# A change to a kernel

A Trainium2 kernel in Tile. Each change is traced through the code before it is run; then its result is given, and at the end why.

## The inputs

From the reference program:

~~~python
D_MODEL = 1024
BATCH = 1
SEQ = 512
DEPTH = 1
MIX_WIDTH = D_MODEL
ATTN_WIDTH = MIX_WIDTH // 2
SSM_WIDTH = MIX_WIDTH - ATTN_WIDTH
HEAD_DIM = 64
N_HEADS = ATTN_WIDTH // HEAD_DIM
DILATED_BRANCHES = ((128, 1), (512, 4), (2048, 16))
BLOCK = 128
SSM_GROUP = 16
N_SSM_GROUPS = SSM_WIDTH // SSM_GROUP
STATE_DIM = 64
D_FF = 2816
IN_WIDTH = 3 * ATTN_WIDTH + SSM_WIDTH
NORM_EPS = 1e-6
DT_MIN = 1e-3
DT_MAX = 1e-1
kernel_name = "hybrid_dilated_alibi_attn_s5_macaron_layer"
_drawn_inputs = setup_inputs
def setup_inputs(seed: int = 0) -> dict:
    key = jax.random.key(seed)
    ks = jax.random.split(key, 24)
    f32 = jnp.float32
    L = DEPTH
    def nrm(k, shape, scale):
        return jax.random.normal(k, shape, f32) * scale
    def gain(k):
        return 1.0 + 0.05 * jax.random.normal(k, (L, D_MODEL), f32)
    n_idx = jnp.arange(STATE_DIM, dtype=f32)
    a_re = -0.5 + 0.01 * jax.random.normal(ks[9], (L, N_SSM_GROUPS, STATE_DIM), f32)
    a_im = math.pi * n_idx + 0.01 * jax.random.normal(ks[10], (L, N_SSM_GROUPS, STATE_DIM), f32)
    log_dt = jax.random.uniform(ks[11], (L, N_SSM_GROUPS), f32,
                                math.log(DT_MIN), math.log(DT_MAX))
    return {
        "x": jax.random.normal(ks[0], (BATCH, SEQ, D_MODEL), f32),
        "ffn1_pre_g": gain(ks[1]),
        "ffn1_w_in": nrm(ks[2], (L, D_MODEL, 2 * D_FF), D_MODEL ** -0.5),
        "ffn1_w_out": nrm(ks[3], (L, D_FF, D_MODEL), D_FF ** -0.5),
        "ffn1_post_g": gain(ks[4]),
        "mix_pre_g": gain(ks[5]),
        "w_mix_in": nrm(ks[6], (L, D_MODEL, IN_WIDTH), D_MODEL ** -0.5),
        "a_re": a_re,
        "a_im": a_im,
        "log_dt": log_dt,
        "b_re": nrm(ks[12], (L, N_SSM_GROUPS, STATE_DIM, SSM_GROUP), (2 * SSM_GROUP) ** -0.5),
        "b_im": nrm(ks[13], (L, N_SSM_GROUPS, STATE_DIM, SSM_GROUP), (2 * SSM_GROUP) ** -0.5),
        "c_re": nrm(ks[14], (L, N_SSM_GROUPS, SSM_GROUP, STATE_DIM), (2 * STATE_DIM) ** -0.5),
        "c_im": nrm(ks[15], (L, N_SSM_GROUPS, SSM_GROUP, STATE_DIM), (2 * STATE_DIM) ** -0.5),
        "d_skip": nrm(ks[16], (L, SSM_WIDTH), 1.0),
        "w_glu": nrm(ks[17], (L, SSM_WIDTH, SSM_WIDTH), SSM_WIDTH ** -0.5),
        "b_glu": nrm(ks[18], (L, SSM_WIDTH), 0.01),
        "w_mix_out": nrm(ks[19], (L, MIX_WIDTH, D_MODEL), MIX_WIDTH ** -0.5),
        "mix_post_g": gain(ks[20]),
        "ffn2_pre_g": gain(ks[21]),
        "ffn2_w_in": nrm(ks[22], (L, D_MODEL, 2 * D_FF), D_MODEL ** -0.5),
        "ffn2_w_out": nrm(ks[23], (L, D_FF, D_MODEL), D_FF ** -0.5),
        "ffn2_post_g": gain(ks[7]),
    }
def setup_inputs(seed=0):
    import zlib
    import numpy as np
    out = dict(_drawn_inputs(seed))
    spreads = {}
    factors = {'a_re': 64.0,
     'b_re': 2.797,
     'b_im': 2.776,
     'c_re': 2.782,
     'c_im': 2.766,
     'b_glu': 23.458,
     'ffn2_post_g': 3.628}
    for name, (base, spread) in spreads.items():
        noise = np.random.default_rng([zlib.crc32(name.encode()), seed]).standard_normal(out[name].shape)
        drawn = base * np.exp(spread * noise) if base else spread * noise
        out[name] = __import__('jax').numpy.asarray(drawn.astype(out[name].dtype))
    for name, factor in factors.items():
        out[name] = (out[name] * factor).astype(out[name].dtype)
    return out
~~~

## The kernel

This version passes the check below. Parts that the changes do not touch are left out, as marked.

~~~python
import math
from contextlib import ExitStack
import concourse.bass as bass
import concourse.tile as tile
from concourse import mybir
from concourse.masks import make_identity
F32 = mybir.dt.float32
F32R = mybir.dt.float32r
I32 = mybir.dt.int32
AF = mybir.ActivationFunctionType
ALU = mybir.AluOpType
AX = mybir.AxisListType
PSUM = bass.MemoryType.PSUM
DRAM = bass.MemoryType.DRAM
P = 128
S = 512
D = 1024
KD = D // P
FF = 2816
NF = FF // P
FMAIN = ((0, 7), (7, 7), (14, 4))
NT = 4
FLAST = ((0, 6), (6, 6), (12, 6))
QOFF = (0, 128, 384, 768, 1280)
RING = 8
HT = S // 2
H = 8
E = 64
NP = 16
T = 4
NCH = S // T
SC = 8
SI = NCH // SC
EPS = 1e-6
BIG = 1e30
class Layer:
    def __init__(self, ctx, tc, a):
        self.tc, self.nc, self.a = tc, tc.nc, a
        pool = lambda n, b, **k: ctx.enter_context(tc.tile_pool(name=n, bufs=b, **k))
        self.cst = pool("cst", 1)
        self.big = pool("big", 6)
        self.wp = pool("wp", 2)
        self.tp = pool("tp", 4)
# ... lines 44 to 47 left out
        self.ident = self.cst.tile([P, P], F32, name="ident")
        make_identity(nc, self.ident)
        self.ones = self.cst.tile([P, 2], F32, name="ones")
        nc.vector.memset(self.ones, 1.0)
        self.mhalf = self.cst.tile([P, 4], F32, name="mhalf")
        nc.scalar.activation(out=self.mhalf, in_=self.ones[:, :1].to_broadcast([P, 4]), func=AF.Copy, scale=-0.5)
        self.mone = self.cst.tile([P, 4], F32, name="mone")
        nc.vector.memset(self.mone, -1.0)
        self.sm = self.cst.tile([P, 52], F32, name="sm")
        self.gh = self.cst.tile([P, 52], F32, name="gh")
    def g(self, i, k, half=False):
        return (self.gh if half else self.sm)[:, 8 * i + k:8 * i + k + 1]
    def b16(self, name, dt=F32):
        return self.big.tile([P, KD, S], dt, name=name, tag="b16")
    def ktiles(self, name, dt=F32):
        t = self.b16(name, dt)
        f = lambda k: t[:, k]
        f.pair = lambda s: t[:, s]
        return f
    def bank(self, name):
        return self.ps.tile([P, S], F32, name=name, tag="bank")
    def tmp(self, name, dt=F32):
        return self.tp.tile([P, S], dt, name=name, tag="tmp")
    def wtiles(self, n, into=None):
        raw = self.wp.tile([P, 1024], F32, name="wraw", tag="wraw", bufs=3)
        if into is None:
            into = [self.wp.tile([P, 1024], F32R, name=t, tag=t, bufs=4) for t in ("whi", "wlo")]
        return [t[:, :n] for t in (raw, *into)]
    def wsplit(self, raw, hi, lo, pool=False, fix=lambda i: i):
        fix(self.nc.scalar.copy(out=hi, in_=raw))
        eng = self.nc.gpsimd if pool else self.nc.vector
        fix(eng.tensor_tensor(out=lo, in0=raw, in1=hi.bitcast(F32), op=ALU.subtract))
    def load(self, src, shape, into=None, pool=False):
        raw, hi, lo = self.wtiles(shape[0] * shape[1], into)
        self.nc.sync.dma_start(out=raw, in_=src)
        self.wsplit(raw, hi, lo, pool)
        v = lambda t: t.rearrange("p (k m) -> p k m", m=shape[1])
        return v(hi), v(lo)
    def tail_weights(self, pool):
        self.tw = [pool.tile([P, KD * NT * P], F32R, name="tw", tag=f"tw{i}", bufs=1) for i in range(2)]
    def load_tail(self, src, c, pool):
        sl = slice(c * 2 * NT * P, (c + 1) * 2 * NT * P)
        self.load(src[c], (2 * NT, P), [t[:, sl] for t in self.tw], pool)
    def fix(self, i):
        return self.tc.keep_in_program_order(i)
    def dma(self, **k):
        return self.fix(self.nc.sync.dma_start(**k))
    def mm(self, *a, fixed=True, **k):
        i = self.nc.tensor.matmul(*a, **k)
        if fixed:
            self.fix(i)
    def mm3(self, out, lh, ll, rh, rl, first, last, fixed=True):
        self.mm(out, lhsT=lh, rhs=rh, start=first, stop=False, fixed=fixed)
        self.mm(out, lhsT=lh, rhs=rl, start=False, stop=False, fixed=fixed)
        self.mm(out, lhsT=ll, rhs=rh, start=False, stop=last, fixed=fixed)
    def mmk(self, o, w, xh, xl, fixed=True, hooks={}):
        for k in range(KD):
            self.mm3(o, w[0][:, k], w[1][:, k], xh(k), xl(k), k == 0, k == KD - 1, fixed)
            if k in hooks:
                hooks[k]()
    def split(self, hi, lo, src, scale=None, fix=lambda i: i):
        nc = self.nc
        if scale is None:
            nc.scalar.copy(out=hi, in_=src)
            nc.vector.tensor_tensor(out=lo, in0=src, in1=hi.bitcast(F32), op=ALU.subtract)
        else:
            fix(nc.scalar.activation(out=hi, in_=src, func=AF.Copy, scale=scale))
            fix(nc.vector.scalar_tensor_tensor(out=lo, in0=src, scalar=scale, in1=hi.bitcast(F32),
                                               op0=ALU.mult, op1=ALU.subtract))
    def sq_acc(self, acc, src, first, eng=None, fix=lambda i: i):
        nc = self.nc
        t = acc
        if not first:
            t = self.tmp("sq")[:, :src.shape[-1]]
        fix(nc.scalar.activation(out=t, in_=src, func=AF.Square))
        if not first:
            i = (eng or nc.vector).tensor_tensor(out=acc, in0=acc, in1=t, op=ALU.add)
            if eng is nc.gpsimd:
                self.fix(i)
    def fold(self, acc, eng, fix):
        fix(eng.tensor_tensor(out=acc[:, :HT], in0=acc[:, :HT], in1=acc[:, HT:], op=ALU.add))
    def rstd(self, acc, y4, r, h0=0, h1=4, folded=False):
# ... lines 130 to 132 left out
        def sums(more=(), fix=lambda i: i, fixp=None):
# ... lines 134 to 141 left out
            v = self.sp.tile([P, 4], F32, name="nv", tag="nv")[:, :n]
# ... lines 143 to 145 left out
        def spread(fix=lambda i: i):
            rp = self.bank("rp")
            for b in range(n):
                self.mm(rp[:, b * P:(b + 1) * P], lhsT=y[:, b:b + 1].to_broadcast([P, P]),
                        rhs=self.ident, start=True, stop=True)
            if r is not None:
                fix(nc.scalar.copy(out=r[:, h0 * P:h1 * P], in_=rp[:, :n * P]))
            return rp[:, :n * P]
        return sums, spread
    def rtiles(self):
        return (self.cst.tile([P, 4], F32, name="r4", tag="r4", bufs=2),
                self.cst.tile([P, S], F32, name="rs", tag="rstd", bufs=2))
    def acct(self):
        return self.cst.tile([P, S], F32, name="acc", tag="acc", bufs=3)
# ... lines 160 to 163 left out
        self.xh, self.xl = self.ktiles("xh", F32R), self.ktiles("xl", F32R)
# ... lines 165 to 206 left out
        r4, r = self.rtiles()
        return o, r4, r, self.rstd(acc, r4, r)
    def boundary(self, y, tail, ipost, half, inext, chunks):
        nc = self.nc
        w = [self.load(c, (KD, P), pool=i % 2 == 1) for i, c in enumerate(chunks)]
        tw = [t.rearrange("p (m k j) -> p m k j", k=NT, j=P) for t in self.tw]
        hs = [slice(0, HT), slice(HT, S)]
        xh, xl = self.ktiles("xh", F32R), self.ktiles("xl", F32R)
        acc2 = self.acct()
        n4, nr = self.rtiles()
        o = [self.bank("first") for _ in w]
        p4 = self.sp.tile([P, 4], F32, name="p4", tag="p4")
        bank, acc = [None], [self.acct(), self.acct()]
# ... lines 220 to 222 left out
        def product(h, m):
            if m % 2 == 0 or m == 7:
                bank[0] = self.bank("yt").rearrange("p (m t) -> p m t", m=2)
            b = bank[0][:, m % 2 if m < 6 else 0]
            for k in range(NT):
                th, tl = tail(k)
                self.mm3(b, tw[0][:, m, k], tw[1][:, m, k], th[:, hs[h]], tl[:, hs[h]], k == 0, k == NT - 1)
            return bank[0]
        def gather(h, m, n, b, fix=lambda i: i):
            ym = y.pair(slice(m, m + n))[:, :, hs[h]]
            fix(nc.vector.tensor_tensor(out=ym, in0=b[:, :n], in1=ym, op=ALU.add))
        def squares(h, m, n, eng, fix=lambda i: i):
            m2 = slice(m % 2, m % 2 + n)
            t = (acc[h] if m == 0 else self.tmp("sq")).rearrange("p (m t) -> p m t", m=2)[:, m2]
            fix(nc.scalar.activation(out=t, in_=y.pair(slice(m, m + n))[:, :, hs[h]], func=AF.Square))
            if m and eng:
                ac = acc[h].rearrange("p (m t) -> p m t", m=2)[:, m2]
                (fix if eng is V else fx)(eng.tensor_tensor(out=ac, in0=ac, in1=t, op=ALU.add))
            return t.rearrange("p m t -> p (m t)")
        def prep(h, k, fix=lambda i: i):
            t = y(k)[:, hs[h]]
            xk = self.x(k)[:, hs[h]]
            fix(nc.vector.scalar_tensor_tensor(out=t, in0=t, scalar=self.g(ipost, k, half), in1=rr[h],
                                               op0=ALU.mult, op1=ALU.mult))
            fix(nc.vector.tensor_tensor(out=xk, in0=t, in1=xk, op=ALU.add))
            self.split(xh(k)[:, hs[h]], xl(k)[:, hs[h]], xk, self.g(inext, k), fix)
            self.sq_acc(acc2[:, hs[h]], xk, k == 0, nc.gpsimd)
        def begin(h, k, only=None):
            for i in range(len(w)) if only is None else (only,):
                self.mm3(o[i][:, hs[h]], w[i][0][:, k], w[i][1][:, k], xh(k)[:, hs[h]], xl(k)[:, hs[h]],
                         k == 0, k == KD - 1)
        V, G, fx = nc.vector, nc.gpsimd, self.fix
        b2 = [self.bank("yt")[:, :HT] for _ in range(2)]
        for ks in (range(NT - 1), (NT - 1,)):
            for m in range(2):
                for k in ks:
                    th, tl = tail(k)
                    self.mm3(b2[m], tw[0][:, m, k], tw[1][:, m, k], th[:, hs[0]], tl[:, hs[0]], k == 0, k == NT - 1)
        for m in range(2):
            gather(0, m, 1, b2[m].unsqueeze(1))
        squares(0, 0, 2, V)
# ... lines 264 to 305 left out
        self.xh, self.xl = xh, xl
        return o, n4, nr, pre[1]
    def ffn_chunks(self, w_in):
        return [w_in[c] for c in (0, NF, 1, NF + 1)]
    def ffn(self, n, first, scope, params):
        nc = self.nc
        last = not params
        w_in, w_out, w_tail = (self.a[n + t] for t in "iot")
        early = scope.enter_context(ExitStack())
        hook = self.tokens_first(scope) if last else self.ssm_params(early)
        o0, _, r, late = first
# ... lines 317 to 328 left out
        def products(f):
            o[f] = []
            for i, c in enumerate((f, NF + f)):
                w = self.ahead.pop(0) if self.ahead else self.load(w_in[c], (KD, P), pool=i == 1)
                b = self.bank("gu")
                self.mmk(b, w, self.xh, self.xl, hooks=between.get((f, i), other[i]))
                o[f].append(b)
        def hidden(f):
            gt, ut = self.tmp("gt"), self.tmp("ut")
            nc.vector.tensor_tensor(out=gt, in0=o[f][0], in1=r, op=ALU.mult)
            nc.scalar.activation(out=gt, in_=gt, func=AF.Silu)
            nc.vector.tensor_tensor(out=ut, in0=o[f][1], in1=r, op=ALU.mult)
            nc.vector.tensor_tensor(out=ut, in0=ut, in1=gt, op=ALU.mult)
            self.split(ah(f % RING), al(f % RING), ut)
        def outp(i):
            f0, nf = FMAIN[i]
            for m in range(KD):
                wh, wl = self.load(w_out[m][:, f0:f0 + nf, :].rearrange("p k m -> p (k m)"), (nf, P), pool=m % 2 == 1)
                b = self.bank("yo")
                for k in range(nf):
                    s = (f0 + k) % RING
                    self.mm3(b, wh[:, k], wl[:, k], ah(s), al(s), k == 0, k == nf - 1)
                if i == 0:
                    nc.scalar.copy(out=y(m), in_=b)
                else:
                    nc.vector.tensor_tensor(out=y(m), in0=b, in1=y(m), op=ALU.add)
# ... lines 355 to 370 left out
        for f in range(NF):
# ... lines 372 to 387 left out
            if f == NF - NT:
                for _ in hook:
                    pass
                early.close()
                self.tail_weights(scope.enter_context(self.tc.tile_pool(name="bd" + n, bufs=1)))
            if f >= NF - NT:
                self.load_tail(w_tail, f - (NF - NT), f % 2 == 1)
        tail = lambda k: (ah((NF - NT + k) % RING), al((NF - NT + k) % RING))
        if last:
            return self.finish(y, tail)
        outp(2)
        return y, tail
    def tokens_first(self, scope):
        nc = self.nc
        pool = scope.enter_context(self.tc.tile_pool(name="fin", bufs=1))
        xt = self.ktiles("xt")
        self.xt = lambda b, d: xt(2 * b + d)
        self.gt = pool.tile([P, 2, S], F32, name="gt")
# ... lines 406 to 412 left out
                nc.scalar.copy(out=self.xt(b, d), in_=o)
    def finish(self, y, tail):
        nc, V, fx = self.nc, self.nc.vector, self.fix
        tw = [t.rearrange("p (k d c) -> p k d c", k=NT, d=2) for t in self.tw]
        sums = self.sp.tile([P, 4, 2], F32, name="sums", tag="sums")
        rs = self.sp.tile([P, 4], F32, name="rs", tag="rs")
        o, yg = {}, {}
        def product(b, d, k0=0, k1=NT):
            if k0 == 0:
                o[b, d] = self.bank("yt")
            ts = slice(b * P, (b + 1) * P)
            for k in range(k0, k1):
                th, tl = tail(k)
                self.mm3(o[b, d], th[:, ts], tl[:, ts], tw[0][:, k, d], tw[1][:, k, d], k == 0, k == NT - 1)
        def gather(b, d):
            fx(V.tensor_tensor(out=y(b, d), in0=o[b, d], in1=y(b, d), op=ALU.add))
            fx(nc.scalar.activation(out=self.tmp("sq"), in_=y(b, d), func=AF.Square, accum_out=sums[:, b, d:d + 1]))
        def gain(b, d):
            yg[b, d] = self.wp.tile([P, S], F32, name="yg", tag="whi", bufs=4)
            fx(V.tensor_tensor(out=yg[b, d], in0=y(b, d), in1=self.gt[:, d], op=ALU.mult))
        def half_sum(b):
            fx(V.tensor_scalar(out=sums[:, b, :1], in0=sums[:, b, :1], scalar1=4.0 / D, scalar2=4.0 * EPS,
                               op0=ALU.mult, op1=ALU.add))
        def scale(b):
            fx(V.scalar_tensor_tensor(out=sums[:, b, :1], in0=sums[:, b, 1:], scalar=4.0 / D, in1=sums[:, b, :1],
                                      op0=ALU.mult, op1=ALU.add))
            fx(nc.gpsimd.tensor_tensor(out=rs[:, b:b + 1], in0=sums[:, b, :1], in1=self.mhalf[:, :1], op=ALU.pow))
        def final(b, d):
            fx(V.scalar_tensor_tensor(out=yg[b, d], in0=yg[b, d], scalar=rs[:, b:b + 1], in1=self.xt(b, d),
                                      op0=ALU.mult, op1=ALU.add))
            fx((nc.scalar if d else nc.sync).dma_start(
                out=self.a["out"][b * P:(b + 1) * P, d * S:(d + 1) * S], in_=yg[b, d]))
        early = [(b, d) for b in range(2) for d in range(2)]
        for b, d in early:
            product(b, d, 0, NT - 1)
        for b, d in early:
            product(b, d, NT - 1)
        for b in range(2, 4):
            for d in range(2):
                product(b, d)
        for b in range(4):
            gather(b, 0)
            gain(b, 0)
            half_sum(b)
            if b:
                final(b - 1, 0)
                final(b - 1, 1)
            gather(b, 1)
            gain(b, 1)
            scale(b)
        for d in range(2):
            final(3, d)
    def ssm_params(self, scope):
        nc, a = self.nc, self.a
        pool, pp = (scope.enter_context(self.tc.tile_pool(name=n, bufs=b)) for n, b in (("prb", 2), ("prm", 1)))
        cnt = [0]
        def new(shape=(NP,), dt=F32, tag=None, bufs=1):
            cnt[0] += 1
            n = tag or f"pp{cnt[0]}"
            return pp.tile([P] + list(shape), dt, name=f"pp{cnt[0]}", tag=n, bufs=bufs)
        V = nc.vector
        tt = lambda o, x, y, op: V.tensor_tensor(out=o, in0=x, in1=y, op=op)
        ts = lambda o, x, s1, s2, o0, o1: V.tensor_scalar(out=o, in0=x, scalar1=s1, scalar2=s2, op0=o0, op1=o1)
        stt = lambda o, x, s, y, o0, o1: V.scalar_tensor_tensor(out=o, in0=x, scalar=s, in1=y, op0=o0, op1=o1)
        MUL, ADD, SUB = ALU.mult, ALU.add, ALU.subtract
        MAGIC = 12582912.0
        ldt, ap, bt, ct = new(), new((2, NP)), new((2, NP, 16)), new((2, NP, 16))
# ... lines 480 to 483 left out
        self.dma(out=dsk[96:P], in_=a["d_skip"])
        self.dma(out=ap, in_=a["a_par"])
        self.dma(out=bt, in_=a["b_par"])
        self.dma(out=ct, in_=a["c_par"])
        def nearest(o, x, scale):
            ts(o, x, scale, MAGIC, MUL, ADD)
            V.tensor_scalar_add(o, o, -MAGIC)
# ... lines 491 to 533 left out
        dt, _ = exp(ldt)
        yield
        al, th = new(), new()
# ... lines 537 to 562 left out
        self.pw = self.cst.tile([P, 2, NP, SI], F32, name="pw")
# ... lines 564 to 590 left out
        gb = [pool.tile([P, NP, T, 2, 16], F32, name="gb", tag="b8") for _ in range(2)]
        for q in range(2):
            nc.gpsimd.memset(gb[q], 0.0)
        G = None
        for j in range(T - 1, -1, -1):
            H = tuple(new((NP, 16), tag=f"G{q}", bufs=2) for q in range(2))
            cmul(H, G or (bt[:, 0], bt[:, 1]), ab[1] if G else f, bc=bc16)
            G = H
# ... lines 599 to 605 left out
        self.w1d = self.dr.tile([P, 2, NP, P], F32, name="w1d")
        self.w2d = self.dr.tile([P, 2, NP, P], F32, name="w2d")
        self.kd = self.dr.tile([32, NP, T, 32], F32, name="kd")
# ... lines 609 to 628 left out
        kb = self.bank("kb")
        for n4 in range(4):
# ... lines 631 to 637 left out
        nc.scalar.copy(out=kt, in_=kb)
        yield
        kc = self.bank("kc")
        for n4 in range(4):
# ... lines 642 to 646 left out
        z = [pool.tile([P, NP, T, 2, 16], F32, name="zb", tag="b8") for _ in range(2)]
# ... lines 648 to 661 left out
    def attn_scores(self, ap, hp, qT, kT):
        nc = self.nc
        order = (3, 0, 2, 1)
        place = []
        for _ in range(2):
            b = [self.bank("sc") for _ in range(3)]
            place.append([b[0][:, 384:], b[1][:, :256], b[0][:, :384], b[2]])
        for t in order:
            for i in range(2):
                rows = slice(i * E, i * E + E)
                self.mm(place[i][t], lhsT=qT[rows, t * P:(t + 1) * P], rhs=kT[rows, :(t + 1) * P], start=True, stop=True)
        out = []
        for i in range(2):
            bias = ap.tile([P, S], F32, name="bias", tag="bias", bufs=2)
            nc.sync.dma_start(out=bias, in_=self.a["bias"][2 * hp + i])
            sc = ap.tile([P, 1280], F32, name="sc", tag="sc", bufs=2)
            nm, den, rd = (ap.tile([P, 4], F32, name=n, tag=n, bufs=2) for n in ("nm", "den", "rd"))
            for t in order:
                so = sc[:, QOFF[t]:QOFF[t + 1]]
                nc.vector.tensor_tensor_reduce(out=so, in0=place[i][t], in1=bias[:, 384 - t * P:], scale=1.0,
                                               scalar=3e38, op0=ALU.add, op1=ALU.min, accum_out=nm[:, t:t + 1])
                nc.scalar.activation(out=so, in_=so, func=AF.Exp, bias=nm[:, t:t + 1], scale=-1.0,
                                     accum_out=den[:, t:t + 1])
            if hp < 2:
                nc.vector.reciprocal(out=rd, in_=den)
            else:
                nc.gpsimd.tensor_tensor(out=rd, in0=den, in1=self.mone, op=ALU.pow)
            for t in range(4):
                so = sc[:, QOFF[t]:QOFF[t + 1]]
                if hp < 2:
                    nc.vector.tensor_scalar_mul(so, so, rd[:, t:t + 1])
                else:
                    nc.scalar.activation(out=so, in_=so, func=AF.Copy, scale=rd[:, t:t + 1])
            out.append(sc)
        return out
    def attn_turn(self, ap, sc):
        nc = self.nc
        b = [self.bank("pt") for _ in range(3)]
        pt = ap.tile([P, 1280], F32, name="ptt", tag="ptt", bufs=2)
        place = (0, 512, 1024, 896)
        for kb in (0, 1, 3, 2):
            for t in range(kb, 4):
                i, o = divmod(place[kb] + (t - kb) * P, S)
                c = QOFF[t] + kb * P
                self.fix(nc.tensor.transpose(b[i][:, o:o + P], sc[:, c:c + P], self.ident))
        for i, n in enumerate((512, 512, 256)):
            nc.scalar.copy(out=pt[:, i * S:i * S + n], in_=b[i][:, :n])
        return [pt[:, place[kb]:place[kb] + (4 - kb) * P] for kb in range(4)]
    def attn_values(self, po, pt, vn):
        for kb in range(4):
            for i in range(2):
                self.mm(po[i * E:i * E + E, kb * P:], lhsT=vn[:, kb, i * E:i * E + E], rhs=pt[i][kb],
                        start=kb == 0, stop=kb == 3)
    def mix_chunks(self):
        return [self.a["wmi"][c] for c in range(12, 16)]
    def mix(self, first, scope):
        early = scope.enter_context(ExitStack())
        ap = early.enter_context(self.tc.tile_pool(name="att", bufs=2))
        nc, a, tc = self.nc, self.a, self.tc
        dr = self.dr
        xh, xl = self.xh, self.xl
        o0, r4, r, late = first
        ud = dr.tile([4, P, T, NCH], F32, name="ud")
        def proj(c, hooks={}, w=None):
            w = w or self.load(a["wmi"][c], (KD, P))
            o = self.bank("prj")
            for k in range(KD):
                self.mm3(o, w[0][:, k], w[1][:, k], xh(k), xl(k), k == 0, k == KD - 1)
                if k in hooks:
                    hooks[k]()
                if k == 3 and not hooks:
                    yield
            t = pr[c] = ap.tile([P, S], F32, name="qkvT"[c // 4] + "T", tag="qk", bufs=5)
            if c < 4:
                self.fix(nc.vector.scalar_tensor_tensor(out=t, in0=o, scalar=-0.125, in1=r, op0=ALU.mult, op1=ALU.mult))
            else:
                self.fix(nc.vector.tensor_tensor(out=t, in0=o, in1=r, op=ALU.mult))
            yield
        pr = {}
        um = self.b16("um").rearrange("p (a n) (b c) -> p a (n b) c", a=2, c=P)
        U, M = um[:, 0], um[:, 1]
        self.fix(nc.gpsimd.memset(M, 0.0))
# ... lines 744 to 746 left out
        for _ in proj(0, {3: late[0], 7: late[1]}):
# ... lines 748 to 759 left out
            nc.scalar.dma_start(out=w1[:, c], in_=self.w1d[:, c])
        for _ in proj(4, w=w4):
            pass
        def turn_v(hp):
            o = self.bank("vt")
            for b in range(4):
                self.fix(nc.tensor.transpose(o[:, b * P:(b + 1) * P], pr[8 + hp][:, b * P:(b + 1) * P], self.ident))
            vn[hp] = ap.tile([P, 4, P], F32, name="vn", tag="vn", bufs=2)
            nc.scalar.copy(out=vn[hp].rearrange("p b c -> p (b c)"), in_=o)
        Hs = self.b16("Hs").rearrange("p (q n) (b k) -> p q (n b) k", q=2, k=NCH)
        ends = ap.tile([P, 2, NP, SC], F32, name="ends", tag="ends", bufs=1)
        def states(n4):
            for c in range(2):
                b = self.bank("st")
                for n in range(4):
                    self.mm(b[:, n * NCH:(n + 1) * NCH], lhsT=w1[:, c, n4 + n], rhs=U[:, n4 + n], start=True, stop=True)
                b = b.rearrange("p (n k) -> p n k", k=NCH)
                nc.scalar.copy(out=Hs[:, c, n4:n4 + 4, SC:], in_=b[:, :, :NCH - SC])
                nc.scalar.copy(out=ends[:, c, n4:n4 + 4], in_=b[:, :, NCH - SC:])
        def outputs(n4):
            w2 = self.wp.tile([P, 2, 4, P], F32, name="w2", tag="wraw", bufs=3)
            nc.sync.dma_start(out=w2, in_=self.w2d[:, :, 4 * n4:4 * n4 + 4])
            b = self.bank("ys")
            for t in range(T):
                ct = slice(t * 32, (t + 1) * 32)
                for q in (None, 0, 1):
                    for n in range(4):
                        i = 4 * n4 + n
                        o = b[n * 32:(n + 1) * 32, t * NCH:(t + 1) * NCH]
                        if q is None:
                            self.mm(o, lhsT=M[:, i, ct], rhs=U[:, i], start=True, stop=False)
                        else:
                            self.mm(o, lhsT=w2[:, q, n, ct], rhs=Hs[:, q, i], start=False, stop=q == 1)
            t, z = self.tmp("ge"), zg[:, n4]
            nc.scalar.activation(out=t, in_=b, func=AF.Square)
            nc.vector.scalar_tensor_tensor(out=t, in0=t, scalar=1.0 / 0.044715, in1=b, op0=ALU.add, op1=ALU.mult)
            nc.scalar.activation(out=t, in_=t, func=AF.Tanh, scale=0.044715 * math.sqrt(2.0 / math.pi))
            nc.vector.scalar_tensor_tensor(out=z, in0=t, scalar=1.0, in1=b, op0=ALU.add, op1=ALU.mult)
            self.split(zt[:, n4], zt[:, 4 + n4], z)
            nc.scalar.mul(z, z, 0.25)
        mo = {}
        def out_attn(m, ks=range(4)):
            if m not in mo:
                mo[m] = self.bank("mo"), self.load(a["wmoa"][m], (4, P))
            o, (wh, wl) = mo[m]
            for k in ks:
                self.mm3(o, wh[:, k], wl[:, k], cat[:, k], cat[:, 4 + k], k == 0, k == 3)
            if 3 in ks:
                nc.scalar.copy(out=y(m), in_=o)
        def pieces():
            for c in (1, 5, 8, 2, 6, 9, 3, 7, 10, 11):
                yield from proj(c)
        fill = pieces()
        f = lambda n=1: [next(fill, None) for _ in range(n)]
        vn = {}
        scores = lambda hp: self.attn_scores(ap, hp, pr[hp], pr[4 + hp])
        turn = lambda sc: self.attn_turn(ap, sc)
        def values(hp, pt):
            po = self.bank("pv")
            self.attn_values(po, pt, vn[hp])
            self.split(cat[:, hp], cat[:, 4 + hp], po)
        f()
        sc = scores(0)
        f(3)
        pt = [turn(sc[0])]
        f()
        pt.append(turn(sc[1]))
        f()
        sc = scores(1)
        states(0)
        states(4)
        turn_v(0)
        states(8)
        states(12)
        cat = self.b16("cat", F32R)
        scan = self.scan(ap, Hs, ends)
        def go(n=1):
            for _ in range(n):
                next(scan, None)
        def fg(n=1):
            for _ in range(n):
                f()
                go()
        values(0, pt)
        go(2)
        pt = [turn(sc[0])]
        fg()
        pt.append(turn(sc[1]))
        fg(5)
        for hp in (2, 3):
            sc = scores(hp)
            fg()
            turn_v(hp - 1)
            fg()
            values(hp - 1, pt)
            if hp == 2:
                go()
                pt = [turn(sc[0])]
                fg()
                pt.append(turn(sc[1]))
                fg(3)
        go(7)
        pt = [turn(sc[0]), turn(sc[1])]
        y = self.ktiles("ymix")
        out_attn(0, range(3))
        go()
        turn_v(3)
        out_attn(1, range(3))
        values(3, pt)
        go()
        out_attn(2, range(3))
        early.close()
        bdm = scope.enter_context(self.tc.tile_pool(name="bdm", bufs=1))
        self.tail_weights(bdm)
        zg = bdm.tile([P, 4, S], F32, name="zg")
        zt = self.b16("zz", F32R)
        tail = lambda c: self.load_tail(a["wmot"], c, False)
        for m in range(3):
            out_attn(m, (3,))
        go()
        out_attn(3)
        for n4 in range(4):
            outputs(n4)
            if n4 < 3:
                if n4 == 0:
                    go()
                out_attn(4 + n4)
                tail(n4)
        st = self.b16("so", F32R)
        so = [st[:, :4], st[:, 4:]]
        wg = [[v[:, 4 * m:4 * m + 4] for v in w] for w in (self.load(a["wgl"][m2], (8, P)) for m2 in range(2))
              for m in range(2)]
        og = {}
        def glu(m, ks=range(4)):
            if m not in og:
                og[m] = self.bank("gl")
            for k in ks:
                self.mm3(og[m], wg[m][0][:, k], wg[m][1][:, k], zt[:, k], zt[:, 4 + k], k == 0, k == 3)
            if 3 in ks:
                t = self.tmp("gt")
                nc.scalar.activation(out=t, in_=og[m], func=AF.Tanh, scale=0.25, bias=self.gh[:, 48 + m:49 + m])
                t2 = self.tmp("go")
                nc.vector.scalar_tensor_tensor(out=t2, in0=t, scalar=1.0, in1=zg[:, m], op0=ALU.add, op1=ALU.mult)
                v = lambda w: w.rearrange("p (s i j) -> p j i s", j=T, s=SC)
                self.split(v(so[0][:, m]), v(so[1][:, m]), t2.rearrange("p (j i s) -> p j i s", j=T, s=SC))
        for m in range(2):
            glu(m, range(3))
        for m in range(2):
            glu(m, (3,))
        glu(2)
        tail(3)
        glu(3)
        out_attn(7)
        return y, lambda i: (so[0][:, i], so[1][:, i])
    def scan(self, ap, Hs, ends):
        V = self.nc.vector
        tt = lambda o, x, y, op: self.fix(V.tensor_tensor(out=o, in0=x, in1=y, op=op))
        MUL, ADD, SUB = ALU.mult, ALU.add, ALU.subtract
        nb = 4
        h = Hs.rearrange("p q n (i s) -> p q n i s", s=SC)
        pw = self.pw
        def tmp(shape):
            t = ap.tile([P, nb * (SI - 1) * SC], F32, name="sx", tag="scan", bufs=3)
            n = math.prod(shape)
            names = " ".join("abcd"[:len(shape)])
            return t[:, :n].rearrange(f"p ({names}) -> p {names}", **dict(zip("abcd", shape)))
        def step(dst, src, pr, pi, shape):
            full = [2] + shape
            both = lambda v: v.unsqueeze(1).to_broadcast([P] + full)
            t1, t2 = tmp(full), tmp(full)
            tt(t1, both(pr), src, MUL)
            tt(t2, both(pi), src, MUL)
            tt(dst, dst, t1, ADD)
            tt(dst[:, 0], dst[:, 0], t2[:, 1], SUB)
            tt(dst[:, 1], dst[:, 1], t2[:, 0], ADD)
        b1 = lambda v: v.unsqueeze(2).to_broadcast([P, NP, SC])
        for i in range(1, SI):
            step(ends if i == SI - 1 else h[:, :, :, i + 1], h[:, :, :, i], b1(pw[:, 0, :, 0]), b1(pw[:, 1, :, 0]),
                 [NP, SC])
            yield
        self.fix(V.memset(h[:, :, :, 0, :1], 0.0))
        self.fix(V.tensor_copy(out=h[:, :, :, 0, 1:], in_=ends[:, :, :, :SC - 1]))
        yield
        for s in range(2, SC):
            step(h[:, :, :, 0, s], h[:, :, :, 0, s - 1], pw[:, 0, :, SI - 1], pw[:, 1, :, SI - 1], [NP])
            yield
        for n in range(0, NP, nb):
            nn = slice(n, n + nb)
            shape = [nb, SI - 1, SC]
            c = h[:, :, nn, 0]
            bp = lambda q: pw[:, q, nn, :SI - 1].unsqueeze(3).to_broadcast([P] + shape)
            bc = lambda q: c[:, q].unsqueeze(2).to_broadcast([P] + shape)
            d = h[:, :, nn, 1:]
            for q in range(2):
                t1, t2 = tmp(shape), tmp(shape)
                tt(t1, bp(0), bc(q), MUL)
                tt(t2, bp(1), bc(1 - q), MUL)
                tt(d[:, q], d[:, q], t1, ADD)
                tt(d[:, q], d[:, q], t2, SUB if q == 0 else ADD)
            yield
    def run(self, parts="fmg"):
        a = self.a
        nxt = {"f": (0, self.ffn_chunks(a["w1i"])), "m": (2, self.mix_chunks()), "g": (4, self.ffn_chunks(a["w2i"]))}
        post = {"f": (1, True), "m": (3, False)}
        ipre, chunks = nxt[parts[0]]
        first = self.start(chunks, ipre)
        for p, q in zip(parts, parts[1:] + " "):
            with ExitStack() as scope:
                if p == "m":
                    out = self.mix(first, scope)
                else:
                    out = self.ffn("w1" if p == "f" else "w2", first, scope, p == "f")
                if p != "g":
                    first = self.boundary(*out, *post[p], *nxt[q])
_SHAPES_OUT = (S, D)
def pack(i):
# ... lines 976 to 979 left out
    def two(w):
        return c(w[:, :, :-NT]), c(w[:, :, -NT:].reshape(4, 2, P, NT, P).transpose(0, 2, 1, 3, 4)).reshape(4, P, -1)
# ... lines 982 to 993 left out
    o["smalls"] = c(np.concatenate([o["smalls"], o["w1i"][0, :, :P]], 1))
    wm = i["w_mix_in"][0]
    o["wmi"] = mt(wm).reshape(16, P, D)
    wo, o["wmot"] = two(mt(i["w_mix_out"][0]))
    o["wmoa"] = wo.reshape(KD, P, 4 * P)
    o["wgl"] = c(mt(i["w_glu"][0]).reshape(2, 2, P, 4 * P).transpose(0, 2, 1, 3)).reshape(2, P, 8 * P)
    st = lambda v: v.reshape(NP, 2, E, *v.shape[2:]).swapaxes(0, 1)
    gp = lambda v: np.moveaxis(st(v), 2, 1).reshape(P, NP, *v.shape[2:])
# ... lines 1002 to 1014 left out
def kernel(**inputs):
# ... lines 1016 to 1020 left out
    aps = {n: nc.dram_tensor(n, v.shape, mybir.dt.from_np(v.dtype), kind="ExternalInput").ap()
           for n, v in arrays.items()}
    aps["out"] = nc.dram_tensor("out", _SHAPES_OUT, F32, kind="ExternalOutput").ap()
# ... lines 1024 to 1029 left out
~~~

## The check

Each version is built for the chip and then run in the instruction-level simulator with its race detector on. The run must end, and the outputs must be finite and agree with the reference within bounds. A version can fail by a data race, a semaphore race, a deadlock, NaN or inf, wrong values, a read of memory that it has not written, or a refusal by the build. The simulator fills memory that was never written with NaN and refuses most reads of bytes that still belong to an earlier tile. Tile gives a tile its slot at its first write; tiles of one tag take their slots in the order in which the code first writes them, while other ready work may be reordered; a deadlock over slots is found when the kernel is built.

## Change 1, to the kernel above

~~~diff
--- before.py
+++ after.py
@@ -83,11 +83,11 @@
         self.wsplit(raw, hi, lo, pool)
         v = lambda t: t.rearrange("p (k m) -> p k m", m=shape[1])
         return v(hi), v(lo)
-    def tail_weights(self, pool):
-        self.tw = [pool.tile([P, KD * NT * P], F32R, name="tw", tag=f"tw{i}", bufs=1) for i in range(2)]
-    def load_tail(self, src, c, pool):
-        sl = slice(c * 2 * NT * P, (c + 1) * 2 * NT * P)
-        self.load(src[c], (2 * NT, P), [t[:, sl] for t in self.tw], pool)
+    def load_tail(self, tp, src, c, pool):
+        if c == 0:
+            self.tw = []
+        self.tw.append([tp.tile([P, 2 * NT * P], F32R, name="tw", tag=f"tw{c}{i}", bufs=1) for i in range(2)])
+        self.load(src[c], (2 * NT, P), self.tw[c], pool)
     def fix(self, i):
         return self.tc.keep_in_program_order(i)
     def dma(self, **k):
@@ -209,7 +209,7 @@
     def boundary(self, y, tail, ipost, half, inext, chunks):
         nc = self.nc
         w = [self.load(c, (KD, P), pool=i % 2 == 1) for i, c in enumerate(chunks)]
-        tw = [t.rearrange("p (m k j) -> p m k j", k=NT, j=P) for t in self.tw]
+        tw = lambda i, m, k: self.tw[m // 2][i].rearrange("p (m k j) -> p m k j", k=NT, j=P)[:, m % 2, k]
         hs = [slice(0, HT), slice(HT, S)]
         xh, xl = self.ktiles("xh", F32R), self.ktiles("xl", F32R)
         acc2 = self.acct()
@@ -226,7 +226,7 @@
             b = bank[0][:, m % 2 if m < 6 else 0]
             for k in range(NT):
                 th, tl = tail(k)
-                self.mm3(b, tw[0][:, m, k], tw[1][:, m, k], th[:, hs[h]], tl[:, hs[h]], k == 0, k == NT - 1)
+                self.mm3(b, tw(0, m, k), tw(1, m, k), th[:, hs[h]], tl[:, hs[h]], k == 0, k == NT - 1)
             return bank[0]
         def gather(h, m, n, b, fix=lambda i: i):
             ym = y.pair(slice(m, m + n))[:, :, hs[h]]
@@ -257,7 +257,7 @@
             for m in range(2):
                 for k in ks:
                     th, tl = tail(k)
-                    self.mm3(b2[m], tw[0][:, m, k], tw[1][:, m, k], th[:, hs[0]], tl[:, hs[0]], k == 0, k == NT - 1)
+                    self.mm3(b2[m], tw(0, m, k), tw(1, m, k), th[:, hs[0]], tl[:, hs[0]], k == 0, k == NT - 1)
         for m in range(2):
             gather(0, m, 1, b2[m].unsqueeze(1))
         squares(0, 0, 2, V)
@@ -389,9 +389,9 @@
                 for _ in hook:
                     pass
                 early.close()
-                self.tail_weights(scope.enter_context(self.tc.tile_pool(name="bd" + n, bufs=1)))
+                tp = scope.enter_context(self.tc.tile_pool(name="bd" + n, bufs=1))
             if f >= NF - NT:
-                self.load_tail(w_tail, f - (NF - NT), f % 2 == 1)
+                self.load_tail(tp, w_tail, f - (NF - NT), f % 2 == 1)
         tail = lambda k: (ah((NF - NT + k) % RING), al((NF - NT + k) % RING))
         if last:
             return self.finish(y, tail)
@@ -413,7 +413,7 @@
                 nc.scalar.copy(out=self.xt(b, d), in_=o)
     def finish(self, y, tail):
         nc, V, fx = self.nc, self.nc.vector, self.fix
-        tw = [t.rearrange("p (k d c) -> p k d c", k=NT, d=2) for t in self.tw]
+        tw = lambda i, k, d: self.tw[k][i][:, d * S:(d + 1) * S]
         sums = self.sp.tile([P, 4, 2], F32, name="sums", tag="sums")
         rs = self.sp.tile([P, 4], F32, name="rs", tag="rs")
         o, yg = {}, {}
@@ -423,7 +423,7 @@
             ts = slice(b * P, (b + 1) * P)
             for k in range(k0, k1):
                 th, tl = tail(k)
-                self.mm3(o[b, d], th[:, ts], tl[:, ts], tw[0][:, k, d], tw[1][:, k, d], k == 0, k == NT - 1)
+                self.mm3(o[b, d], th[:, ts], tl[:, ts], tw(0, k, d), tw(1, k, d), k == 0, k == NT - 1)
         def gather(b, d):
             fx(V.tensor_tensor(out=y(b, d), in0=o[b, d], in1=y(b, d), op=ALU.add))
             fx(nc.scalar.activation(out=self.tmp("sq"), in_=y(b, d), func=AF.Square, accum_out=sums[:, b, d:d + 1]))
@@ -707,14 +707,15 @@
         for i, n in enumerate((512, 512, 256)):
             nc.scalar.copy(out=pt[:, i * S:i * S + n], in_=b[i][:, :n])
         return [pt[:, place[kb]:place[kb] + (4 - kb) * P] for kb in range(4)]
-    def attn_values(self, po, pt, vn):
+    def attn_values(self, po, pt, vn, hp):
         for kb in range(4):
             for i in range(2):
-                self.mm(po[i * E:i * E + E, kb * P:], lhsT=vn[:, kb, i * E:i * E + E], rhs=pt[i][kb],
+                self.mm(po[i * E:i * E + E, kb * P:], lhsT=vn[:, kb, (2 * hp + i) * E:(2 * hp + i + 1) * E], rhs=pt[i][kb],
                         start=kb == 0, stop=kb == 3)
     def mix_chunks(self):
         return [self.a["wmi"][c] for c in range(12, 16)]
     def mix(self, first, scope):
+        sx = scope.enter_context(self.tc.tile_pool(name="scan", bufs=2))
         early = scope.enter_context(ExitStack())
         ap = early.enter_context(self.tc.tile_pool(name="att", bufs=2))
         nc, a, tc = self.nc, self.a, self.tc
@@ -731,12 +732,25 @@
                     hooks[k]()
                 if k == 3 and not hooks:
                     yield
-            t = pr[c] = ap.tile([P, S], F32, name="qkvT"[c // 4] + "T", tag="qk", bufs=5)
+            t = pr[c] = ap.tile([P, S], F32, name="qkT"[c // 4] + "T", tag="qk", bufs=4)
             if c < 4:
                 self.fix(nc.vector.scalar_tensor_tensor(out=t, in0=o, scalar=-0.125, in1=r, op0=ALU.mult, op1=ALU.mult))
             else:
                 self.fix(nc.vector.tensor_tensor(out=t, in0=o, in1=r, op=ALU.mult))
             yield
+        def proj_v(b0):
+            o = [self.bank("prv") for _ in range(2)]
+            for k in range(KD):
+                wh, wl = wv[k // 2]
+                for b in range(2):
+                    ts = slice((b0 + b) * P, (b0 + b + 1) * P)
+                    self.mm3(o[b], xh(k)[:, ts], xl(k)[:, ts], wh[:, k % 2], wl[:, k % 2], k == 0, k == KD - 1)
+                if k % 2:
+                    if k == KD - 1:
+                        for b in range(2):
+                            nc.scalar.activation(out=vn[:, b0 + b], in_=o[b], func=AF.Copy,
+                                                 scale=r4[:, b0 + b:b0 + b + 1])
+                    yield
         pr = {}
         um = self.b16("um").rearrange("p (a n) (b c) -> p a (n b) c", a=2, c=P)
         U, M = um[:, 0], um[:, 1]
@@ -760,14 +774,8 @@
             nc.scalar.dma_start(out=w1[:, c], in_=self.w1d[:, c])
         for _ in proj(4, w=w4):
             pass
-        def turn_v(hp):
-            o = self.bank("vt")
-            for b in range(4):
-                self.fix(nc.tensor.transpose(o[:, b * P:(b + 1) * P], pr[8 + hp][:, b * P:(b + 1) * P], self.ident))
-            vn[hp] = ap.tile([P, 4, P], F32, name="vn", tag="vn", bufs=2)
-            nc.scalar.copy(out=vn[hp].rearrange("p b c -> p (b c)"), in_=o)
         Hs = self.b16("Hs").rearrange("p (q n) (b k) -> p q (n b) k", q=2, k=NCH)
-        ends = ap.tile([P, 2, NP, SC], F32, name="ends", tag="ends", bufs=1)
+        ends = sx.tile([P, 2, NP, SC], F32, name="ends", tag="ends", bufs=1)
         def states(n4):
             for c in range(2):
                 b = self.bank("st")
@@ -777,15 +785,15 @@
                 nc.scalar.copy(out=Hs[:, c, n4:n4 + 4, SC:], in_=b[:, :, :NCH - SC])
                 nc.scalar.copy(out=ends[:, c, n4:n4 + 4], in_=b[:, :, NCH - SC:])
         def outputs(n4):
-            w2 = self.wp.tile([P, 2, 4, P], F32, name="w2", tag="wraw", bufs=3)
-            nc.sync.dma_start(out=w2, in_=self.w2d[:, :, 4 * n4:4 * n4 + 4])
+            w2 = w2s[n4]
             b = self.bank("ys")
+            bt = b.rearrange("p (s i t) -> p t i s", s=SC, t=T)
             for t in range(T):
                 ct = slice(t * 32, (t + 1) * 32)
                 for q in (None, 0, 1):
                     for n in range(4):
                         i = 4 * n4 + n
-                        o = b[n * 32:(n + 1) * 32, t * NCH:(t + 1) * NCH]
+                        o = bt[n * 32:(n + 1) * 32, t]
                         if q is None:
                             self.mm(o, lhsT=M[:, i, ct], rhs=U[:, i], start=True, stop=False)
                         else:
@@ -807,84 +815,93 @@
             if 3 in ks:
                 nc.scalar.copy(out=y(m), in_=o)
         def pieces():
-            for c in (1, 5, 8, 2, 6, 9, 3, 7, 10, 11):
+            for c in (1, 5):
+                yield from proj(c)
+            wv.extend(self.load(a["wmv"][k2], (2, S)) for k2 in range(4))
+            for b in (0, 2):
+                yield from proj_v(b)
+            for c in (2, 6, 3, 7):
                 yield from proj(c)
         fill = pieces()
         f = lambda n=1: [next(fill, None) for _ in range(n)]
-        vn = {}
+        wv = []
         scores = lambda hp: self.attn_scores(ap, hp, pr[hp], pr[4 + hp])
         turn = lambda sc: self.attn_turn(ap, sc)
         def values(hp, pt):
             po = self.bank("pv")
-            self.attn_values(po, pt, vn[hp])
-            self.split(cat[:, hp], cat[:, 4 + hp], po)
+            self.attn_values(po, pt, vn, hp)
+            nc.scalar.copy(out=cat[:, hp], in_=po)
+            return lambda: self.fix(nc.vector.tensor_tensor(out=cat[:, 4 + hp], in0=po, in1=cat[:, hp].bitcast(F32),
+                                                            op=ALU.subtract))
         f()
         sc = scores(0)
+        vn = ap.tile([P, 4, S], F32, name="vn", tag="vn", bufs=1)
         f(3)
-        pt = [turn(sc[0])]
-        f()
-        pt.append(turn(sc[1]))
-        f()
-        sc = scores(1)
-        states(0)
-        states(4)
-        turn_v(0)
-        states(8)
-        states(12)
+        pt = [turn(sc[0]), turn(sc[1])]
+        for n4 in range(0, NP, 4):
+            states(n4)
         cat = self.b16("cat", F32R)
-        scan = self.scan(ap, Hs, ends)
+        scan = self.scan(sx, Hs, ends)
         def go(n=1):
             for _ in range(n):
                 next(scan, None)
-        def fg(n=1):
-            for _ in range(n):
+        def fg(*n):
+            for i in n:
                 f()
-                go()
-        values(0, pt)
+                go(i)
+        fg(1, 1, 1, 2)
+        sc = scores(1)
+        fg(1, 1, 1, 1)
+        low = values(0, pt)
+        go()
+        low()
+        fg(1)
+        pt = [turn(sc[0])]
+        fg(1)
+        pt.append(turn(sc[1]))
+        fg(1, 1)
+        low = values(1, pt)
+        go()
+        low()
+        sc = scores(2)
+        fg(1, 1, 2, 2)
+        pt = [turn(sc[0]), turn(sc[1])]
+        sc = scores(3)
+        y = self.ktiles("ymix")
         go(2)
-        pt = [turn(sc[0])]
-        fg()
-        pt.append(turn(sc[1]))
-        fg(5)
-        for hp in (2, 3):
-            sc = scores(hp)
-            fg()
-            turn_v(hp - 1)
-            fg()
-            values(hp - 1, pt)
-            if hp == 2:
-                go()
-                pt = [turn(sc[0])]
-                fg()
-                pt.append(turn(sc[1]))
-                fg(3)
-        go(7)
+        out_attn(0, (0, 1))
+        out_attn(1, (0, 1))
+        low = values(2, pt)
+        go(2)
+        low()
+        out_attn(2, (0, 1))
+        go()
+        for m in range(3):
+            out_attn(m, (2,))
         pt = [turn(sc[0]), turn(sc[1])]
-        y = self.ktiles("ymix")
-        out_attn(0, range(3))
         go()
-        turn_v(3)
-        out_attn(1, range(3))
-        values(3, pt)
-        go()
-        out_attn(2, range(3))
+        out_attn(3, range(3))
+        low = values(3, pt)
         early.close()
         bdm = scope.enter_context(self.tc.tile_pool(name="bdm", bufs=1))
-        self.tail_weights(bdm)
+        w2s = [bdm.tile([P, 2, 4, P], F32, name="w2", tag=f"tw{3 - n // 2}{n % 2}", bufs=1) for n in range(4)]
+        for n in range(4):
+            self.dma(out=w2s[n], in_=self.w2d[:, :, 4 * n:4 * n + 4])
         zg = bdm.tile([P, 4, S], F32, name="zg")
         zt = self.b16("zz", F32R)
-        tail = lambda c: self.load_tail(a["wmot"], c, False)
-        for m in range(3):
+        tail = lambda c: self.load_tail(bdm, a["wmot"], c, False)
+        out_attn(4, range(3))
+        go()
+        low()
+        for m in range(5):
             out_attn(m, (3,))
-        go()
-        out_attn(3)
+            if m % 2:
+                go()
+        go(9)
         for n4 in range(4):
             outputs(n4)
-            if n4 < 3:
-                if n4 == 0:
-                    go()
-                out_attn(4 + n4)
-                tail(n4)
+        for c in range(2):
+            tail(c)
         st = self.b16("so", F32R)
         so = [st[:, :4], st[:, 4:]]
         wg = [[v[:, 4 * m:4 * m + 4] for v in w] for w in (self.load(a["wgl"][m2], (8, P)) for m2 in range(2))
@@ -900,18 +917,17 @@
                 nc.scalar.activation(out=t, in_=og[m], func=AF.Tanh, scale=0.25, bias=self.gh[:, 48 + m:49 + m])
                 t2 = self.tmp("go")
                 nc.vector.scalar_tensor_tensor(out=t2, in0=t, scalar=1.0, in1=zg[:, m], op0=ALU.add, op1=ALU.mult)
-                v = lambda w: w.rearrange("p (s i j) -> p j i s", j=T, s=SC)
-                self.split(v(so[0][:, m]), v(so[1][:, m]), t2.rearrange("p (j i s) -> p j i s", j=T, s=SC))
-        for m in range(2):
+                self.split(so[0][:, m], so[1][:, m], t2)
+        for m in range(4):
             glu(m, range(3))
-        for m in range(2):
+        for c in range(2, 4):
+            tail(c)
+        for m in range(4):
             glu(m, (3,))
-        glu(2)
-        tail(3)
-        glu(3)
-        out_attn(7)
+        for m in range(5, KD):
+            out_attn(m)
         return y, lambda i: (so[0][:, i], so[1][:, i])
-    def scan(self, ap, Hs, ends):
+    def scan(self, sx, Hs, ends):
         V = self.nc.vector
         tt = lambda o, x, y, op: self.fix(V.tensor_tensor(out=o, in0=x, in1=y, op=op))
         MUL, ADD, SUB = ALU.mult, ALU.add, ALU.subtract
@@ -919,7 +935,7 @@
         h = Hs.rearrange("p q n (i s) -> p q n i s", s=SC)
         pw = self.pw
         def tmp(shape):
-            t = ap.tile([P, nb * (SI - 1) * SC], F32, name="sx", tag="scan", bufs=3)
+            t = sx.tile([P, nb * (SI - 1) * SC], F32, name="sx", tag="scan", bufs=2)
             n = math.prod(shape)
             names = " ".join("abcd"[:len(shape)])
             return t[:, :n].rearrange(f"p ({names}) -> p {names}", **dict(zip("abcd", shape)))
@@ -956,7 +972,7 @@
                 tt(t2, bp(1), bc(1 - q), MUL)
                 tt(d[:, q], d[:, q], t1, ADD)
                 tt(d[:, q], d[:, q], t2, SUB if q == 0 else ADD)
-            yield
+                yield
     def run(self, parts="fmg"):
         a = self.a
         nxt = {"f": (0, self.ffn_chunks(a["w1i"])), "m": (2, self.mix_chunks()), "g": (4, self.ffn_chunks(a["w2i"]))}
@@ -994,6 +1010,7 @@
     o["smalls"] = c(np.concatenate([o["smalls"], o["w1i"][0, :, :P]], 1))
     wm = i["w_mix_in"][0]
     o["wmi"] = mt(wm).reshape(16, P, D)
+    o["wmv"] = c(wm[:, D:D + S].reshape(4, 2, P, S).transpose(0, 2, 1, 3)).reshape(4, P, 2 * S)
     wo, o["wmot"] = two(mt(i["w_mix_out"][0]))
     o["wmoa"] = wo.reshape(KD, P, 4 * P)
     o["wgl"] = c(mt(i["w_glu"][0]).reshape(2, 2, P, 4 * P).transpose(0, 2, 1, 3)).reshape(2, P, 8 * P)
~~~

### Trace

1. Hunks, in order:
 - `load_tail`: one [P, 2*4*128 = 1024] F32R tile per chunk and half, tags `tw{c}{i}`, replaces two [P, 4096] tiles.
 - `boundary`, `finish`: `tw` becomes an index function over `self.tw[c][i]`; `ffn` passes the pool `tp` to `load_tail`.
 - `attn_values`: takes `vn` whole, with `hp`.
 - `mix`: pool `scan` (`sx`) is opened before `early`; tag `qk` goes from 5 to 4; new `proj_v` fills `vn` [P, 4, 512] using two banks; `turn_v` is removed; `ends` moves to `sx`.
 - `outputs`: reads `w2s[n4]` in slots of tags `tw30`, `tw31`, `tw20`, `tw21`, and writes PSUM through the strided view `bt`.
 - Schedule: new interleaving of `f`, `go`, `turn`, `values`, `out_attn`, `tail`, `glu`.
 - `glu`: splits `t2` with no permutation.
 - `scan`: temporaries in `sx` with bufs 2; one yield per `q`.
 - `pack`: adds `wmv`.

2. Tail tiles. In `boundary` the old index m in 0..7 with row (m k j) sits at m*512 + k*128. The new one picks chunk m//2, then m%2: m = 0 is chunk 0 offset 0, m = 3 is chunk 1 offset 512, m = 7 is chunk 3 offset 512. Old chunk c covered columns c*1024 on, so the bytes agree. In `finish` the old (k d c) has k*1024 + d*512, and the new one uses chunk k, columns d*512. These agree. `self.tw = []` runs at c = 0, and chunks are appended in order 0..3, in `mix` also (`tail(0)`, `tail(1)`, then 2, 3).

3. Do the `w2s` tags collide with the tail? n = 0 takes `tw30`, n = 1 `tw31`, n = 2 `tw20`, n = 3 `tw21`. Each w2 tile is 2*4*128 = 1024 fp32, the size of a tail tile. `tail(0)` and `tail(1)` use other tags. `tail(2)` and `tail(3)` are first written after all `outputs`, whose matmuls are the last readers of `w2s`. The release does not depend on the later tail, so no cycle arises here.

4. Does `fill` produce each projection before its reader? Two yields per `proj`, four per `proj_v`: 4 + 8 + 8 = 20. `f()` and `f(3)` give 4, so `pr[1]` and `pr[5]` exist before `scores(1)`. `fg(1,1,1,2)` reaches 8 (blocks 0, 1 of `vn`), and the next four reach 12 (blocks 2, 3) before `values(0)`. Then 13 to 16 finish `pr[2]`, `pr[6]` before `scores(2)`, and 17 to 20 finish `pr[3]`, `pr[7]` before `scores(3)`. Everything is produced in time.

5. Scan count. SI = 16, so 15 + 1 + 6 + 8 = 30 yields. The `go` counts run 5, 9, 10, 11, 12, 14, 15, 21, 23, 25, 26, 27 up to `early.close()`, then 28, and two in the `m % 2` loop make 30; `go(9)` drains it before `outputs(0)`. Scan tiles now live in `sx`, which outlives `early`. In the last phase `d[:, q]` starts at index 1 and `c` is index 0, so splitting by `q` does not overwrite a source.

6. `outputs` with `start=True`. For a fixed t all q finish on the four quadrants before the next t begins, so a start that clears a bank × quadrant's bits (the Trainium skill's PSUM page) never interrupts an open group. The columns are disjoint. `glu` drops exactly the permutation that `bt` now applies: (j i s) to (s i j).

7. PSUM banks near the end. Live tiles: `mo[0..2]`, then three banks per `turn`, then `mo[3]`, `pv`, `mo[4]`. The `turn` banks are released by their copies. At `mo[4]` five `mo` banks and one `pv` bank are live. The pool's count is in a line left out; six is no more than `scores` alone takes at once. No trouble follows from the printed lines.

8. Weight slots. `out_attn` executes `mo[m] = self.bank("mo"), self.load(a["wmoa"][m], (4, P))`, and `load` calls `wtiles`, which takes a fresh tile of each of the tags `whi` and `wlo` with `bufs=4`, [P, 1024] whatever n is. How many are held by unfinished `mo` entries?
 - `out_attn(0, (0, 1))`: slot 1. `out_attn(1, (0, 1))`: slot 2. `out_attn(2, (0, 1))`: slot 3.
 - `out_attn(m, (2,))` for m = 0..2 takes no tile and finishes none, because k = 3 is outstanding.
 - `out_attn(3, range(3))`: slot 4.
 - `out_attn(4, range(3))`: a fifth `whi` and a fifth `wlo`.

9. Is one of the four released before the fifth is written? The last reader of `mo[0]`'s tiles is the k = 3 matmul from `for m in range(5): out_attn(m, (3,))`, written after `out_attn(4, range(3))`, `go()` and `low()`. Between `out_attn(3, range(3))` and `out_attn(4, range(3))` stand `values(3, pt)`, `early.close()`, the `w2s` DMAs and tile declarations. None of them reads the last k of an earlier `mo`. So all four slots remain owned.

10. Could the scheduler run the k = 3 matmuls of `mo[0]` first, as ready work? They need `cat[:, 3]`, which `values(3)` and `low()` write. But `mm3` calls `mm` with `fixed=True`, and `mm` passes each matmul to `keep_in_program_order`. Hence the matmuls of `out_attn(4, range(3))` must precede those of `out_attn(0, (3,))` on TensorE. The first need `whi` of `mo[4]`, written by `nc.scalar.copy(out=hi, in_=raw)`, which needs the slot of `mo[0]`, released only by the second. That is a cycle.

11. Did the passing code already hold five? It opened `mo[0..2]`, closed all three with `(3,)`, then called `out_attn(3)` complete: at most three partly done and four never exceeded. The new fifth open entry comes from this change alone.

12. Other loads: `wv` takes four tiles of 2*512 = 1024 and keeps them through `proj_v(2)`; no other `load` is emitted before those eight pieces end, so they fit exactly. The final `glu` holds two `wgl` loads while `tail` passes its own `into`, so it needs only `wraw`; `out_attn(5..7)` follow complete.

13. Forecast: the arithmetic and layouts hold up, but five weight pairs are open on tags of four slots while TensorE order is fixed. This holds on every schedule and is met when slots are assigned, so a deadlock should be reported at build.

Verdict before the run: it deadlocks (chance of passing: 4 in 100).

### Result

The version deadlocked.

~~~text
DeadlockException: Deadlock detected!
Tile whi_4605 (needed by I-4608, InstTensorCopy from kernel.py::77) is waiting for a slot of tag 'whi' (without tag= or offset=, a tile's tag is its name) of pool 'wp' (bufs=4); all of that tag's slots are held by whi_4448, whi_4461, whi_4497, whi_4565.
Tile wraw_4953 (needed by I-4954, InstDMACopy from kernel.py::82) is waiting for a slot of tag 'wraw' (without tag= or offset=, a tile's tag is its name) of pool 'wp' (bufs=3); all of that tag's slots are held by wraw_4604, wraw_4899, wraw_4905.
If the tiles on a line above must be live at the same time, raise bufs= for their tag or give some of them another tag.
  line 1041, in kernel: with tile.TileContext(nc) as tc:
~~~

## Trying a fix

Steps 8 to 10 found it: `whi_4605` is the fifth pair's tile, and `whi_4448`, `whi_4461`, `whi_4497`, `whi_4565` belong to `mo[0]` to `mo[3]`. The `wraw` line follows, since `wraw_4604` cannot be split. The repair must open `mo[4]` only after `mo[0]` closes.

~~~diff
--- before.py
+++ after.py
@@ -891,9 +891,8 @@
         zt = self.b16("zz", F32R)
         tail = lambda c: self.load_tail(bdm, a["wmot"], c, False)
-        out_attn(4, range(3))
         go()
         low()
         for m in range(5):
-            out_attn(m, (3,))
+            out_attn(m, (3,) if m < 4 else range(4))
             if m % 2:
                 go()
~~~

At most four pairs are now open: `mo[4]` loads after the last matmuls of `mo[0]` to `mo[3]`, which need only `cat` and pairs already loaded. The fixed order then agrees with the slot order, and the raw tile drains. The scan still gets its 30 steps and one PSUM bank fewer is held. The remaining risk is a fault that the deadlock hid, in `outputs`, the shared `tw` tags or the values, though the trace's checks of these hold up. Chance of passing: 85 in 100.

The patched version passed the check.

The patched version passed, so the patch cures the fault, though it was not run on a chip. It gives up part of the change: the first three k of `mo[4]` no longer precede `low()` in the code. "must open `mo[4]` only after `mo[0]` closes" is too narrow: more `bufs` or another tag, as the message offers, could break the cycle too. The split of `mo[4]` waits only for `mo[0]`, not all four.

## Why change 1 failed

The deciding rule joins two orders: a tag's slot is free only after the last use of the tile in it, and `mm`, with its default `fixed=True`, pins each matmul through `keep_in_program_order`, so a later matmul cannot overtake to free one. Both come from the code and from Tile's slots. Before the change, the three products opened early were closed before a fourth was opened.

On a chip. The build stops while the instructions are being ordered, so no program exists and nothing reaches a chip.

The trace in hindsight. The forecast was right. Step 8 decided it by counting the pairs that unfinished products hold; steps 9 and 10 closed the escape. Step 10 errs in a detail: `low()` writes `cat[:, 7]`, not `cat[:, 3]`. The k = 3 matmuls read both, so its cycle stands. The recounts agree: 20 pieces of `fill` and 30 yields of `scan`. The result confirms the slot count of steps 8 and 9. Step 7's six banks could not be set against the pool's size, which is in a left-out line; the patched version holds fewer there, so its pass does not test that count. The blocked `wraw` line was not foreseen; it takes all three raw tiles that the message names, not `wraw_4604` alone.

To carry over. When a change splits products so that more of them stay open across a phase, count the tiles each open product holds against their tag's `bufs`, and check whether the last use that frees the first slot must come after work that needs the next.
